# A change to a kernel

A Trainium2 kernel in Tile for eight cores. Each change is traced through the code before it is run; then its result is given, and at the end why.

## The inputs

From the reference program:

~~~python
D_MODEL = 1024
BATCH = 1
SEQ = 512
DEPTH = 1
CHUNK = 64
Q_BLOCK = 128
N_META = 16
SB_HEADS = 8
SB_HEAD_DIM = 64
GLA_HEADS = 4
GLA_HEAD_DK = 128
GLA_HEAD_DV = 256
GATE_RANK = 16
GATE_TAU = 16.0
D_FF = 2816
CONV_W = 3
N_BRANCHES = 2
EPS = 1e-6
SB_WIDTH = SB_HEADS * SB_HEAD_DIM
GLA_K_WIDTH = GLA_HEADS * GLA_HEAD_DK
GLA_V_WIDTH = GLA_HEADS * GLA_HEAD_DV
IN_WIDTHS = (SB_WIDTH, SB_WIDTH, SB_WIDTH, GLA_K_WIDTH, GLA_K_WIDTH, GLA_V_WIDTH, GLA_V_WIDTH, GATE_RANK, N_BRANCHES * D_MODEL)
IN_TOTAL = 3 * SB_WIDTH + 2 * GLA_K_WIDTH + 2 * GLA_V_WIDTH + GATE_RANK + N_BRANCHES * D_MODEL
kernel_name = "hybrid_stickbreak_gla_convffn_block"
_drawn_inputs = setup_float32
def setup_float32(seed: int = 0) -> dict:
    key = jax.random.key(0)
    ks = jax.random.split(key, 20)
    f32 = jnp.float32
    def nrm(k, shape, scale):
        return jax.random.normal(k, shape, f32) * scale
    def gain(k, n):
        return 1.0 + 0.02 * jax.random.normal(k, (DEPTH, n), f32)
    return {
        "x": nrm(ks[0], (BATCH, SEQ, D_MODEL), 1.0),
        "meta_tokens": nrm(ks[1], (N_META, D_MODEL), 1.0),
        "norm_mix_pre": gain(ks[2], D_MODEL),
        "w_in": nrm(ks[3], (DEPTH, D_MODEL, IN_TOTAL), D_MODEL ** -0.5),
        "w_gk_up": nrm(ks[4], (DEPTH, GATE_RANK, GLA_K_WIDTH), GATE_RANK ** -0.5),
        "b_gk": nrm(ks[5], (DEPTH, GLA_K_WIDTH), 0.1),
        "gla_head_norm": gain(ks[6], GLA_HEAD_DV),
        "w_sb_out": nrm(ks[7], (DEPTH, SB_WIDTH, D_MODEL), SB_WIDTH ** -0.5),
        "w_gla_out": nrm(ks[8], (DEPTH, GLA_V_WIDTH, D_MODEL), GLA_V_WIDTH ** -0.5),
        "w_o": nrm(ks[9], (DEPTH, D_MODEL, D_MODEL), D_MODEL ** -0.5),
        "norm_mix_post": gain(ks[10], D_MODEL),
        "norm_ffn_pre": gain(ks[11], D_MODEL),
        "w_ffn_up": nrm(ks[12], (DEPTH, D_MODEL, D_FF), D_MODEL ** -0.5),
        "w_ffn_gate": nrm(ks[13], (DEPTH, D_MODEL, D_FF), D_MODEL ** -0.5),
        "conv_w": nrm(ks[14], (DEPTH, CONV_W, D_FF), CONV_W ** -0.5),
        "conv_b": nrm(ks[15], (DEPTH, D_FF), 0.02),
        "w_ffn_down": nrm(ks[16], (DEPTH, D_FF, D_MODEL), D_FF ** -0.5),
        "norm_ffn_post": gain(ks[17], D_MODEL),
    }
def setup_float32(seed=0):
    import zlib
    import numpy as np
    out = dict(_drawn_inputs(seed))
    spreads = {}
    factors = {'gla_head_norm': 4.892,
     'norm_mix_post': 3.547,
     'norm_ffn_pre': 3.407,
     'conv_b': 4.79,
     'norm_ffn_post': 4.973}
    for name, (base, spread) in spreads.items():
        noise = np.random.default_rng([zlib.crc32(name.encode()), seed]).standard_normal(out[name].shape)
        drawn = base * np.exp(spread * noise) if base else spread * noise
        out[name] = __import__('jax').numpy.asarray(drawn.astype(out[name].dtype))
    for name, factor in factors.items():
        out[name] = (out[name] * factor).astype(out[name].dtype)
    return out
def setup_inputs():
    return {k: jnp.asarray(v).astype(jnp.bfloat16) for k, v in setup_float32(0).items()}
~~~

## The kernel

This version passes the check below. Lines that stand in the diff are not repeated here, as marked.

~~~python
from concourse import mybir, bass
from concourse.masks import make_identity
F = mybir.ActivationFunctionType
A = mybir.AluOpType
G = [list(range(8))]
ALL = ("core_a", "core_b", "hbm")
def input_shard_spec():
    return {
        "w_gk_up": (None, None, ("core_a", "core_b")),
        "b_gk": (None, ("core_a", "core_b")),
        "gla_head_norm": (None, "hbm"),
        "w_ffn_up": (None, None, ALL),
        "w_ffn_gate": (None, None, ALL),
        "conv_w": (None, None, ALL),
        "conv_b": (None, ALL),
    }
def kernel(tc, ins, outs):
    nc = tc.nc
    bf = mybir.dt.bfloat16
    f32 = mybir.dt.float32
    V, S, P, T = nc.vector, nc.scalar, nc.gpsimd, nc.tensor
    out = outs[0]
# ... lines 23 to 39 stand in the diff
        V.memset(negtri[:], -1.0)
        P.affine_select(out=negtri[:], in_=negtri[:], pattern=[[-1, 128]], compare_op=A.is_ge, fill=0.0, base=0, channel_multiplier=1)
        smask = sb([128, 128], bf, "smask")
        V.memset(smask[:], 0.0)
        P.affine_select(out=smask[:], in_=smask[:], pattern=[[1, 128]], compare_op=A.is_ge, fill=-1e30, base=-1, channel_multiplier=-1)
        cmask = sb([128, 128], bf, "cmask")
        V.memset(cmask[:], 1.0)
        P.affine_select(out=cmask[:], in_=cmask[:], pattern=[[1, 128]], compare_op=A.is_ge, fill=0.0, base=0, channel_multiplier=-1)
        V.memset(cmask[0:64, 64:128], 0.0)
        pairm = sb([128, 2, 64], f32, "pairm")
        V.tensor_copy(pairm[0:64, 0, :], ident[0:64, 0:64])
        V.tensor_copy(pairm[0:64, 1, :], ident[0:64, 0:64])
        V.tensor_copy(pairm[64:128, 0, :], ident[64:128, 64:128])
        V.tensor_copy(pairm[64:128, 1, :], ident[64:128, 64:128])
        epsc = sb([128, 1], f32, "epsc")
# ... lines 55 to 62 stand in the diff
            xt.append(t)
            if j == 0:
                nc.sync.dma_start(out=t[16:128, :], in_=x[0, 0:112, :])
                S.dma_start(out=t[0:16, :], in_=ins["meta_tokens"][:, :])
# ... lines 67 to 86 stand in the diff
        for nm, off, n in groups:
            wcol[nm] = (c0, n)
            c0 += n
        wsl = {}
        for nm, off, n in groups:
            if nm in ("k", "gv"):
                continue
# ... lines 94 to 111 stand in the diff
        for w, nm in ((wsb, "w_sb_out"), (wgl, "w_gla_out"), (wo, "w_o")):
            for i in range(2 if nm == "w_sb_out" else 4):
                nc.sync.dma_start(out=w[:, 2 * i:2 * i + 2, :], in_=ins[nm][0, 256 * i:256 * i + 256, :].rearrange("(k p) c -> p k c", p=128))
        wup = sb([128, 8, 352], bf, "wup")
        wga = sb([128, 8, 352], bf, "wga")
        for w, nm in ((wup, "w_ffn_up"), (wga, "w_ffn_gate")):
            for i in range(2):
                nc.sync.dma_start(out=w[:, 4 * i:4 * i + 4, :], in_=ins[nm][0, 512 * i:512 * i + 512, :].rearrange("(k p) c -> p k c", p=128))
        MT = [(0, 128), (128, 128), (256, 96)]
        crow = sb([12, 128], bf, "crow")
        V.memset(crow[:], 0.0)
        for m, (m0, mn) in enumerate(MT):
            nc.sync.dma_start(out=crow[4 * m:4 * m + 3, 0:mn], in_=ins["conv_w"][0, :, m0:m0 + mn])
            nc.sync.dma_start(out=crow[4 * m + 3:4 * m + 4, 0:mn], in_=ins["conv_b"][0:1, m0:m0 + mn])
# ... lines 126 to 132 stand in the diff
            if m < 2:
                t = sb([128, 8, 1024], bf, f"wd{m}")
                wd.append([t[:, r, :] for r in range(8)])
                for i in range(4):
                    nc.sync.dma_start(out=t[0:mn, 2 * i:2 * i + 2, :], in_=src[m0:m0 + mn, 2 * i:2 * i + 2, :])
            else:
                ts = [sb([128, 1024], bf, f"wd2_{r}", ["x0", "x1", "x2", "x3", "x4", "w_gq", "w_gk", "w_gr"][r]) for r in range(8)]
# ... lines 140 to 146 stand in the diff
            ssq = pool.tile([128, 1], f32, name="ssq", tag="ssq", bufs=5)
            S.activation(junk[0:n, :], xt[j][0:n, :], F.Square, accum_out=ssq[0:n, :])
            lg = pool.tile([128, 1], f32, name="lg", tag="lg", bufs=5)
            S.activation(lg[0:n, :], ssq[0:n, :], F.Ln, scale=1.0 / 1024, bias=epsc[0:n, :])
            rs = pool.tile([128, 1], f32, name="rs", tag="rs", bufs=5)
            S.activation(rs[0:n, :], lg[0:n, :], F.Exp, scale=-0.5)
            dg = pool.tile([128, 128], bf, name="dg", tag="dg", bufs=5)
            V.tensor_scalar(dg[0:n, 0:n], ident[0:n, 0:n], rs[0:n, :], None, A.mult)
            for hf in range(2):
                pt = ps("p", 5)
                for k in range(4):
                    T.matmul(pt[:, 128 * k:128 * k + n], lhsT=xt[j][0:n, 128 * (4 * hf + k):128 * (4 * hf + k) + 128], rhs=dg[0:n, 0:n], start=True, stop=True)
# ... lines 159 to 164 stand in the diff
                pt = ps("p", 5)
                for k in range(8):
# ... lines 167 to 180 stand in the diff
            T.matmul(pt[:, 0:tn], lhsT=gku[:], rhs=glr[:, t0:t0 + tn], start=True, stop=True)
            S.activation(sp[:, t0:t0 + tn], pt[:, 0:tn], F.Softplus, scale=-1.0, bias=nbgk[:])
        zb = [ps("z", 3) for _ in range(3)]
        ZP = [(0, 0, 512, 0, 0), (1, 128, 400, 1, 0), (0, 512, 16, 1, 400), (2, 256, 272, 2, 0), (3, 384, 144, 2, 272), (4, 512, 16, 2, 416)]
# ... lines 185 to 192 stand in the diff
                    continue
                kk = kn(j)
                diag = q0 == 128 * j
                T.matmul(zb[b][0:kk, o:o + n], lhsT=kT[:, 128 * j:128 * j + kk], rhs=qT[:, q0:q0 + n], start=(o == 0), stop=False, skip_group_check=True)
                if diag:
                    T.matmul(zb[b][0:kk, o:o + kk], lhsT=ident[0:kk, 0:kk], rhs=smask[0:kk, 0:kk], start=False, stop=False, skip_group_check=True)
            if b < 2:
                S.activation(spz[:, b, 0:BW[b]], zb[b][:, 0:BW[b]], F.Softplus)
# ... lines 201 to 215 stand in the diff
        V.tensor_copy(mid[:, 0:8], C[:, 0:512].rearrange("p (c t) -> p c t", c=8)[:, :, 31])
        V.tensor_copy(mid[:, 8:9], C[:, 519:520])
        D = sb([128, 528], f32, "D")
        V.tensor_tensor(D[:, 0:512].rearrange("p (c t) -> p c t", c=8), C[:, 0:512].rearrange("p (c t) -> p c t", c=8), mid[:, 0:8].unsqueeze(2).broadcast_to([128, 8, 64]), A.subtract)
        V.tensor_scalar(D[:, 512:528], C[:, 512:528], mid[:, 8:9], None, A.subtract)
        V.tensor_scalar(D[:], D[:], 640.0, -640.0, A.min, A.max)
        eq = sb([128, 528], f32, "eq")
        ek = sb([128, 528], f32, "ek")
        S.activation(eq[:], D[:], F.Exp, scale=-1.0 / 16)
        S.activation(ek[:], D[:], F.Exp, scale=1.0 / 16)
        dm = sb([128, 8], f32, "dm")
# ... lines 227 to 232 stand in the diff
                    continue
                kk = kn(j)
                T.matmul(zb[b][0:kk, o:o + n], lhsT=negtri[0:kk, 0:kk], rhs=spz[0:kk, b, o:o + n], start=False, stop=False, skip_group_check=True)
                for (j2, q2, n2, b2, o2) in ZP:
                    if j2 <= j:
                        continue
                    lo, hi = max(q0, q2), min(q0 + n, q2 + n2)
                    if lo >= hi:
                        continue
                    k2 = kn(j2)
                    T.matmul(zb[b][0:kk, o + lo - q0:o + hi - q0], lhsT=negone[0:k2, 0:kk], rhs=spz[0:k2, b2, o2 + lo - q2:o2 + hi - q2], start=False, stop=False, skip_group_check=True)
            if b < 2:
                S.activation(wz[:, b, 0:BW[b]], zb[b][:, 0:BW[b]], F.Exp)
# ... lines 246 to 255 stand in the diff
        ptk = ps("p", 5, [128, 512], bf)
        for j in range(4):
            T.transpose(ptk[:, 128 * j:128 * j + 128], kt[:, 128 * j:128 * j + 128], ident[:])
        V.tensor_copy(ktok[:].rearrange("p a b -> p (a b)"), ptk[:])
        pa = ps("p", 5)
        pa4 = ps("p", 5)
        for j in range(5):
            n = kn(j)
            T.matmul((pa[0:n, 128 * j:128 * j + n] if j < 4 else pa4[0:n, 0:n]), lhsT=kt[:, 128 * j:128 * j + n], rhs=qt[:, 128 * j:128 * j + n], start=True, stop=True, skip_group_check=True)
        att = sb([128, 5, 128], bf, "att")
        V.tensor_tensor(att[:, 0:4, :], pa[:].rearrange("p (a b) -> p a b", a=4), cmask[:].unsqueeze(1).broadcast_to([128, 4, 128]), A.mult)
        V.tensor_tensor(att[0:16, 4, 0:16], pa4[0:16, 0:16], cmask[0:16, 0:16], A.mult)
        U = sb([128, 8, 128], f32, "U")
        Tb = sb([128, 8, 128], bf, "Tb")
        pb = [ps("p", 5) for _ in range(2)]
        for c in range(8):
            b0 = 64 * (c % 2)
            T.matmul(pb[c % 2][:, 128 * (c // 2):128 * (c // 2) + 128], lhsT=ktok[b0:b0 + 64, c // 2, :], rhs=vt[b0:b0 + 64, c // 2, 64:192], start=True, stop=True, skip_group_check=True)
        for c in range(8):
            bc = pb[c % 2][:, 128 * (c // 2):128 * (c // 2) + 128]
            if c == 0:
                V.tensor_copy(U[:, 0, :], bc)
# ... lines 278 to 283 stand in the diff
            for (j, q0, n, b, o) in ZP:
                lo, hi = max(q0, t0), min(q0 + n, t0 + tn)
                if lo >= hi:
                    continue
                kk = kn(j)
                for cg in range(2):
                    T.matmul(po[hi_][64 * cg:64 * cg + 64, lo - t0:hi - t0], lhsT=vt[0:kk, j, 0:64], rhs=wz[0:kk, b, o + lo - q0:o + hi - q0], start=(lo == t0 and j == 0), stop=False, skip_group_check=True)
# ... lines 291 to 308 stand in the diff
        poo = [ps("p", 5) for _ in HALF]
        def pieces(c):
            a, b = 64 * c, 64 * c + (64 if c < 8 else 16)
            r = []
            for hi_, (t0, tn) in enumerate(HALF):
                lo, hi = max(a, t0), min(b, t0 + tn)
                if lo < hi:
                    r.append((hi_, lo, hi))
            return r
        for hf in range(2):
            for j in range(5):
                n = kn(j)
                t0, tn = HALF[hf]
                lo, hi = max(128 * j, t0), min(128 * j + n, t0 + tn)
                if lo < hi:
                    T.matmul(poo[hf][:, lo - t0:hi - t0], lhsT=vt[0:n, j, 64:192], rhs=att[0:n, j, lo - 128 * j:hi - 128 * j], start=(lo == t0), stop=False, skip_group_check=True)
            for c in range(1, 9):
                for hi_, lo, hi in pieces(c):
                    if hi_ != hf:
                        continue
                    t0 = HALF[hf][0]
                    T.matmul(poo[hf][:, lo - t0:hi - t0], lhsT=Tb[:, c - 1, :], rhs=qt[:, lo:hi], start=False, stop=False, skip_group_check=True)
# ... lines 331 to 362 stand in the diff
        V.tensor_copy(sbx[64:128], s2[64:128, 1])
        hss = sb([128, 4, 66], f32, "hss")
        o2 = orx[:, :, 66:132].rearrange("p (h b) t -> p b h t", b=2)
        V.tensor_tensor(hss[:], o2[:, 0], o2[:, 1], A.add)
        lnh = sb([128, 264], f32, "lnh")
        rsh = sb([128, 4, 66], f32, "rsh")
        S.activation(lnh[:], hss[:].rearrange("p a b -> p (a b)"), F.Ln, scale=1.0 / 256, bias=epsc[:])
        S.activation(rsh[:].rearrange("p a b -> p (a b)"), lnh[:], F.Exp, scale=-0.5)
        on = sb([128, 8, 66], bf, "on", "kt")
        V.tensor_tensor(on[:].rearrange("p (h b) t -> p h b t", b=2), orx[:, :, 0:66].rearrange("p (h b) t -> p h b t", b=2), rsh[:].unsqueeze(2).broadcast_to([128, 4, 2, 66]), A.mult)
        mp = sb([128, 8, 66], bf, "mp", "osq")
        psb = [ps("z", 3) for _ in range(2)]
        pgl = [ps("p", 5) for _ in range(2)]
        for hf in range(2):
            for m in range(4):
# ... lines 378 to 417 stand in the diff
            V.tensor_tensor(mg[:, sl, :], mg[:, sl, :], r1[:].unsqueeze(1).broadcast_to([128, 4, 66]), A.mult)
            V.tensor_tensor(h1[:, sl, :], mg[:, sl, :], xoT[:, sl, :], A.add)
            S.activation(hsq[:, sl, :], h1[:, sl, :], F.Square)
        r2 = chan_rstd(hsq, epsc, "b")
        for hf in range(2):
            sl = slice(4 * hf, 4 * hf + 4)
            V.tensor_tensor(hg[:, sl, :], h1[:, sl, :], g_fpre[:, sl].unsqueeze(2).broadcast_to([128, 4, 66]), A.mult)
        hs = [sb([128, 4, 64], bf, f"hs{i}") for i in range(2)]
        hh = sb([128, 8, 2], bf, "hh")
        for hf in range(2):
            sl = slice(4 * hf, 4 * hf + 4)
# ... lines 429 to 444 stand in the diff
        T.transpose(pcw[:, 0:12], crow[:], ident[0:12, 0:12])
        V.tensor_copy(cw[:].rearrange("p a b -> p (a b)"), pcw[:, 0:12])
        phal = ps("z", 3)
# ... lines 448 to 476 stand in the diff
            for r in range(8):
                for hf in range(2):
                    T.matmul(pd[64 * hf:64 * hf + 64, :], lhsT=arx[m][0:mn, r, :], rhs=wd[m][r][0:mn, 512 * hf:512 * hf + 512], start=(m == 0 and r == 0), stop=(m == 2 and r == 7), skip_group_check=True)
        jk = sb([128, 512], bf, "jk")
        fss = sb([128, 1], f32, "fss")
        S.activation(jk[:], pd[:], F.Square, accum_out=fss[:])
        fg = sb([128, 512], f32, "fg")
        V.tensor_tensor(fg[:], pd[:], gfp[:], A.mult)
        ppr = ps("z", 3)
        T.matmul(ppr[:, 0:1], lhsT=pairm[:].rearrange("p a b -> p (a b)"), rhs=fss[:], start=True, stop=True)
        fl = sb([128, 1], f32, "fl")
# ... lines 488 to 499 stand in the diff
~~~

## The check

Each version is built for the chip and then run in the instruction-level simulator with its race detector on. The run must end, and the outputs must be finite and agree with the reference within bounds. A version can fail by a data race, a semaphore race, a deadlock, NaN or inf, wrong values, a read of memory that it has not written, or a refusal by the build. The simulator fills memory that was never written with NaN and refuses most reads of bytes that still belong to an earlier tile. Tile gives a tile its slot at its first write; tiles of one tag take their slots in the order in which the code first writes them, while other ready work may be reordered; a deadlock over slots is found when the kernel is built.

## Change 1, to the kernel above

~~~diff
--- before.py
+++ after.py
@@ -23,17 +23,26 @@
     x = ins["x"]
     HALF = [(0, 272), (272, 256)]
     EPS = 1e-6
-    with tc.sbuf_pool(name="sb", bufs=1) as pool, tc.psum_pool(name="ps", bufs=1) as psum:
+    with tc.sbuf_pool(name="sb", bufs=1) as pool, tc.psum_pool(name="ps", bufs=1) as psum, nc.allow_low_precision(reason="gates are sent as bf16"), tc.manual_schedule(engines={mybir.EngineType.PE, mybir.EngineType.Activation}):
         def sb(shape, dt, name, tag=None):
             return pool.tile(shape, dt, name=name, tag=tag or name)
         def ps(tag, n, shape=None, dt=None):
             return psum.tile(shape or [128, 512], dt or f32, name=tag, tag=tag, bufs=n)
+        LNEXP = "natural_log_exp_and_others"
+        S.preload_act_table_set(LNEXP)
         pid = nc.sync.partition_id()
         hid = pid // 2
+        ones = sb([128, 128], bf, "ones")
+        V.memset(ones[:], 1.0)
+        onef = sb([128, 528], bf, "onef")
+        V.memset(onef[:], 1.0)
         ident = sb([128, 128], bf, "ident")
         make_identity(nc, ident[:])
-        ones = sb([128, 128], bf, "ones")
-        V.memset(ones[:], 1.0)
+        def warm(n, cols=512):
+            w = ps("p", 5)
+            for _ in range(n):
+                T.matmul(w[:, 0:cols], lhsT=ones[:], rhs=onef[:, 0:cols], start=True, stop=True)
+        warm(9)
         negone = sb([128, 128], bf, "negone")
         V.memset(negone[:], -1.0)
         negtri = sb([128, 128], bf, "negtri")
@@ -55,8 +64,6 @@
         V.memset(epsc[:], EPS)
         eps4 = sb([128, 1], f32, "eps4")
         V.memset(eps4[:], 4 * EPS)
-        onef = sb([128, 528], bf, "onef")
-        V.memset(onef[:], 1.0)
         xt = []
         for j in range(5):
             t = sb([128, 1024], bf, f"x{j}")
@@ -67,20 +74,14 @@
             else:
                 n = 128 if j < 4 else 16
                 nc.sync.dma_start(out=t[0:n, :], in_=x[0, 128 * j - 16:128 * j - 16 + n, :])
-        vrow = sb([26, 128], bf, "vrow")
-        vcol = sb([128, 26], f32, "vcol")
-        S.dma_start(out=vrow[0:8, :], in_=ins["norm_mix_pre"][0].rearrange("(k p) -> k p", p=128))
-        S.dma_start(out=vrow[24:25, :], in_=ins["b_gk"][0:1, :])
-        S.dma_start(out=vrow[25:26, :], in_=ins["gla_head_norm"][0:1, :])
-        S.dma_start(out=vrow[8:16, :], in_=ins["norm_mix_post"][0].rearrange("(k p) -> k p", p=128))
-        S.dma_start(out=vrow[16:24, :], in_=ins["norm_ffn_pre"][0].rearrange("(k p) -> k p", p=128))
-        pvc = ps("p", 5, [128, 512], bf)
-        T.transpose(pvc[:, 0:26], vrow[:], ident[0:26, 0:26])
-        V.tensor_copy(vcol[:], pvc[:, 0:26])
-        g_pre, g_post, g_fpre = vcol[:, 0:8], vcol[:, 8:16], vcol[:, 16:24]
+        gprow = sb([8, 128], bf, "gprow")
+        vrow = sb([18, 128], bf, "vrow")
+        S.dma_start(out=gprow[:], in_=ins["norm_mix_pre"][0].rearrange("(k p) -> k p", p=128))
+        S.dma_start(out=vrow[16:17, :], in_=ins["b_gk"][0:1, :])
+        nc.sync.dma_start(out=vrow[17:18, :], in_=ins["gla_head_norm"][0:1, :])
         win = ins["w_in"]
-        groups = [("glr", 4608, 16), ("q", 64 * pid, 64), ("k", 512 + 64 * pid, 64), ("v", 1024 + 64 * pid, 64),
-                  ("gv", 2560 + 128 * pid, 128), ("gq", 1536 + 128 * hid, 128), ("gk", 2048 + 128 * hid, 128),
+        groups = [("q", 64 * pid, 64), ("k", 512 + 64 * pid, 64), ("glr", 4608, 16), ("v", 1024 + 64 * pid, 64),
+                  ("gv", 2560 + 128 * pid, 128), ("gk", 2048 + 128 * hid, 128), ("gq", 1536 + 128 * hid, 128),
                   ("gr", 3584 + 128 * pid, 128), ("gs", 4624 + 128 * pid, 128), ("gg", 5648 + 128 * pid, 128)]
         wcol = {}
         c0 = 0
@@ -94,18 +95,18 @@
             n2 = {"q": 128, "v": 192}.get(nm, n)
             wsl[nm] = sb([128, 8, n2], bf, "w_" + nm)
         wsl["k"], wsl["gv"] = wsl["q"], wsl["v"]
+        gku = sb([16, 128], bf, "gku")
         for nm, off, n in groups:
+            if nm == "gv":
+                nc.sync.dma_start(out=gku[:], in_=ins["w_gk_up"][0])
+            if nm == "gr":
+                xo = sb([66, 1024], bf, "xo")
+                nc.sync.dma_start(out=xo[0:64, :], in_=x[0, bass.ds(64 * pid, 64), :])
+                nc.sync.dma_start(out=xo[64:66, :], in_=ins["meta_tokens"][14:16, :])
+                nc.sync.dma_start(out=vrow[0:8, :], in_=ins["norm_mix_post"][0].rearrange("(k p) -> k p", p=128))
+                nc.sync.dma_start(out=vrow[8:16, :], in_=ins["norm_ffn_pre"][0].rearrange("(k p) -> k p", p=128))
             o0 = 64 if nm in ("k", "gv") else 0
             nc.sync.dma_start(out=wsl[nm][:, :, o0:o0 + n], in_=win[0, :, bass.ds(off, n)].rearrange("(k p) c -> p k c", p=128))
-        gku = sb([16, 128], bf, "gku")
-        S.dma_start(out=gku[:], in_=ins["w_gk_up"][0])
-        nbgk = sb([128, 1], f32, "nbgk")
-        V.tensor_scalar(nbgk[:], vcol[:, 24:25], -1.0, None, A.mult)
-        hghn = sb([128, 1], f32, "hghn")
-        V.tensor_scalar(hghn[:], vcol[:, 25:26], 0.5, None, A.mult)
-        xo = sb([66, 1024], bf, "xo")
-        nc.sync.dma_start(out=xo[0:64, :], in_=x[0, bass.ds(64 * pid, 64), :])
-        S.dma_start(out=xo[64:66, :], in_=ins["meta_tokens"][14:16, :])
         wsb = sb([128, 4, 1024], bf, "wsb")
         wgl = sb([128, 8, 1024], bf, "wgl")
         wo = sb([128, 8, 1024], bf, "wo")
@@ -126,7 +127,7 @@
         cw = sb([128, 3, 4], f32, "cw")
         gfp = sb([128, 512], bf, "gfp")
         for hf in range(2):
-            S.dma_start(out=gfp[64 * hf:64 * hf + 64, :], in_=ins["norm_ffn_post"][0:1, 512 * hf:512 * hf + 512].broadcast_to([64, 512]))
+            nc.sync.dma_start(out=gfp[64 * hf:64 * hf + 64, :], in_=ins["norm_ffn_post"][0:1, 512 * hf:512 * hf + 512].broadcast_to([64, 512]))
         wd = []
         for m, (m0, mn) in enumerate(MT):
             src = ins["w_ffn_down"][0].rearrange("(r q) c -> q r c", q=352)
@@ -140,7 +141,12 @@
                 wd.append([t[:] for t in ts])
                 for r in range(8):
                     nc.sync.dma_start(out=ts[r][0:mn, :], in_=src[m0:m0 + mn, r, :])
+        pvc = ps("z", 3, [128, 512], bf)
+        T.transpose(pvc[:, 0:8], gprow[:], ident[0:8, 0:8])
+        g_pre = sb([128, 8], f32, "g_pre")
+        V.tensor_copy(g_pre[:], pvc[:, 0:8])
         hnT = sb([128, 8, 528], bf, "hnT")
+        dgs = []
         for j in range(5):
             n = 128 if j < 4 else 16
             junk = pool.tile([128, 1024], bf, name="junk", tag="junk", bufs=1)
@@ -159,6 +165,7 @@
                 V.tensor_tensor(hnT[:, 4 * hf:4 * hf + 4, 128 * j:128 * j + n],
                                 pt[:].rearrange("p (k t) -> p k t", k=4)[:, :, 0:n],
                                 g_pre[:, 4 * hf:4 * hf + 4].unsqueeze(2).broadcast_to([128, 4, n]), A.mult)
+        S.preload_act_table(F.Softplus)
         def projT(nm, m):
             res = []
             for (t0, tn) in HALF:
@@ -167,14 +174,37 @@
                     T.matmul(pt[0:m, 0:tn], lhsT=wsl[nm][:, k, 0:m], rhs=hnT[:, k, t0:t0 + tn], start=(k == 0), stop=(k == 7))
                 res.append((pt, t0, tn))
             return res
-        glr = sb([16, 528], bf, "glr")
-        for pt, t0, tn in projT("glr", 16):
-            V.tensor_copy(glr[:, t0:t0 + tn], pt[0:16, 0:tn])
         qT = sb([64, 528], bf, "qT")
         kT = sb([64, 528], bf, "kT")
         for pt, t0, tn in projT("q", 128):
             S.activation(qT[:, t0:t0 + tn], pt[0:64, 0:tn], F.Copy, scale=0.125)
             V.tensor_copy(kT[:, t0:t0 + tn], pt[64:128, 0:tn])
+        glr = sb([16, 528], bf, "glr")
+        pgr = ps("p", 5)
+        for k in range(8):
+            for i in range(4):
+                T.matmul(pgr[32 * i:32 * i + 16, 0:132], lhsT=wsl["glr"][:, k, 0:16], rhs=hnT[:, k, 132 * i:132 * i + 132], start=(k == 0), stop=(k == 7), tile_position=(0, 32 * i))
+        for i in range(4):
+            V.tensor_copy(glr[:, 132 * i:132 * i + 132], pgr[32 * i:32 * i + 16, 0:132])
+        vcol = sb([128, 18], f32, "vcol")
+        pvc = ps("z", 3, [128, 512], bf)
+        T.transpose(pvc[:, 0:18], vrow[:], ident[0:18, 0:18])
+        V.tensor_copy(vcol[:], pvc[:, 0:18])
+        g_post, g_fpre, ghn = vcol[:, 0:8], vcol[:, 8:16], vcol[:, 17:18]
+        nbgk = sb([128, 1], f32, "nbgk")
+        V.tensor_scalar(nbgk[:], vcol[:, 16:17], -1.0, None, A.mult)
+        vt = sb([128, 5, 192], bf, "vt")
+        def kn(j):
+            return 128 if j < 4 else 16
+        def vproj(js):
+            pt = ps("p", 5)
+            for u, j in enumerate(js):
+                n = kn(j)
+                for k in range(8):
+                    T.matmul(pt[0:n, 192 * u:192 * u + 192], lhsT=hnT[:, k, 128 * j:128 * j + n], rhs=wsl["v"][:, k, :], start=(k == 0), stop=(k == 7))
+            n = kn(js[0])
+            V.tensor_copy(vt[0:n, js[0]:js[0] + len(js), :], pt[0:n, 0:192 * len(js)].rearrange("p (u c) -> p u c", u=len(js)))
+        vproj((0, 1))
         sp = sb([128, 528], f32, "sp")
         for t0, tn in HALF:
             pt = ps("p", 5)
@@ -185,8 +215,6 @@
         BW = [512, 416, 432]
         spz = sb([128, 3, 512], bf, "spz")
         wz = sb([128, 3, 512], bf, "wz")
-        def kn(j):
-            return 128 if j < 4 else 16
         for b in range(3):
             for (j, q0, n, bb, o) in ZP:
                 if bb != b:
@@ -201,15 +229,9 @@
             else:
                 S.activation(spz[:, b, 0:416], zb[b][:, 0:416], F.Softplus)
                 S.activation(spz[0:16, b, 416:432], zb[b][0:16, 416:432], F.Softplus)
-        vt = sb([128, 5, 192], bf, "vt")
-        for i, js in enumerate(((0, 1), (2, 3), (4,))):
-            pt = ps("p", 5)
-            for u, j in enumerate(js):
-                n = kn(j)
-                for k in range(8):
-                    T.matmul(pt[0:n, 192 * u:192 * u + 192], lhsT=hnT[:, k, 128 * j:128 * j + n], rhs=wsl["v"][:, k, :], start=(k == 0), stop=(k == 7))
-            n = kn(js[0])
-            V.tensor_copy(vt[0:n, js[0]:js[0] + len(js), :], pt[0:n, 0:192 * len(js)].rearrange("p (u c) -> p u c", u=len(js)))
+        vproj((2, 3))
+        vproj((4,))
+        S.preload_act_table_set(LNEXP)
         C = sb([128, 528], f32, "C")
         V.tensor_tensor_scan(C[:], onef[:], sp[:], 0.0, A.mult, A.add)
         mid = sb([128, 9], f32, "mid")
@@ -227,6 +249,10 @@
         V.tensor_tensor(dm[:], mid[:, 1:9], mid[:, 0:8], A.subtract)
         en = sb([128, 8], f32, "en")
         S.activation(en[:], dm[:], F.Exp, scale=-1.0 / 16)
+        qt = sb([128, 528], bf, "qt")
+        kt = sb([128, 528], bf, "kt")
+        for pt, t0, tn in projT("gk", 128):
+            V.tensor_tensor(kt[:, t0:t0 + tn], pt[:, 0:tn], ek[:, t0:t0 + tn], A.mult)
         for b in range(3):
             for (j, q0, n, bb, o) in ZP:
                 if bb != b:
@@ -246,10 +272,6 @@
             else:
                 S.activation(wz[:, b, 0:416], zb[b][:, 0:416], F.Exp)
                 S.activation(wz[0:16, b, 416:432], zb[b][0:16, 416:432], F.Exp)
-        qt = sb([128, 528], bf, "qt")
-        kt = sb([128, 528], bf, "kt")
-        for pt, t0, tn in projT("gk", 128):
-            V.tensor_tensor(kt[:, t0:t0 + tn], pt[:, 0:tn], ek[:, t0:t0 + tn], A.mult)
         for pt, t0, tn in projT("gq", 128):
             V.scalar_tensor_tensor(qt[:, t0:t0 + tn], pt[:, 0:tn], 128.0 ** -0.5, eq[:, t0:t0 + tn], A.mult, A.mult)
         ktok = sb([128, 4, 128], bf, "ktok")
@@ -278,6 +300,18 @@
             else:
                 V.scalar_tensor_tensor(U[:, c, :], U[:, c - 1, :], en[:, c - 1:c], bc, A.mult, A.add)
             S.activation(Tb[:, c, :], U[:, c, :], F.Identity, scale=en[:, c:c + 1])
+        er = sb([128, 528], f32, "tr")
+        sr = sb([128, 528], f32, "sr")
+        for pt, t0, tn in projT("gr", 128):
+            S.activation(er[:, t0:t0 + tn], pt[:, 0:tn], F.Exp, scale=-1.0)
+            V.tensor_scalar(er[:, t0:t0 + tn], er[:, t0:t0 + tn], 1.0, None, A.add)
+            V.reciprocal(er[:, t0:t0 + tn], er[:, t0:t0 + tn])
+            V.tensor_tensor(sr[:, t0:t0 + tn], er[:, t0:t0 + tn], pt[:, 0:tn], A.mult)
+        xoT = sb([128, 8, 66], bf, "xoT")
+        pxo = ps("p", 5, [128, 8, 66], bf)
+        for k in range(8):
+            T.transpose(pxo[:, k, :], xo[:, 128 * k:128 * k + 128], ident[0:66, 0:66])
+        V.tensor_copy(xoT[:], pxo[:])
         sbs = sb([128, 8, 66], bf, "sbs")
         po = [ps("z", 3) for _ in HALF]
         for hi_, (t0, tn) in enumerate(HALF):
@@ -291,18 +325,6 @@
         V.tensor_copy(sbs[:, 0:4, 0:64], po[0][:, 16:272].rearrange("p (r t) -> p r t", r=4))
         V.tensor_copy(sbs[:, 4:8, 0:64], po[1][:, 0:256].rearrange("p (r t) -> p r t", r=4))
         V.tensor_copy(sbs[:, :, 64:66], po[0][:, 14:16].unsqueeze(1).broadcast_to([128, 8, 2]))
-        tr_ = sb([128, 528], f32, "tr")
-        sr = sb([128, 528], f32, "sr")
-        for pt, t0, tn in projT("gr", 128):
-            S.activation(tr_[:, t0:t0 + tn], pt[:, 0:tn], F.Tanh, scale=0.5)
-            V.scalar_tensor_tensor(sr[:, t0:t0 + tn], tr_[:, t0:t0 + tn], 1.0, pt[:, 0:tn], A.add, A.mult)
-        gts = sb([128, 8, 132], bf, "gts")
-        for gi, nm in enumerate(("gs", "gg")):
-            tg = sb([128, 528], f32, "tg" + nm)
-            for pt, t0, tn in projT(nm, 128):
-                S.activation(tg[:, t0:t0 + tn], pt[:, 0:tn], F.Tanh, scale=0.5)
-            V.tensor_scalar(gts[:, :, 66 * gi:66 * gi + 64], tg[:, 16:528].rearrange("p (r t) -> p r t", r=8), 1.0, None, A.add)
-            V.tensor_scalar(gts[:, :, 66 * gi + 64:66 * gi + 66], tg[:, 14:16].unsqueeze(1).broadcast_to([128, 8, 2]), 1.0, None, A.add)
         os_ = sb([128, 8, 132], bf, "os")
         osq = sb([128, 528], bf, "osq")
         CH = [(0, 0, 64)]
@@ -331,32 +353,43 @@
             t0, tn = HALF[hf]
             S.activation(osq[:, t0:t0 + tn], poo[hf][:, 0:tn], F.Square)
             x0 = 16 if hf == 0 else 0
-            V.scalar_tensor_tensor(os_[:, 4 * hf:4 * hf + 4, 0:64], poo[hf][:, x0:x0 + 256].rearrange("p (r t) -> p r t", r=4), hghn[:], sr[:, t0 + x0:t0 + x0 + 256].rearrange("p (r t) -> p r t", r=4), A.mult, A.mult)
+            V.scalar_tensor_tensor(os_[:, 4 * hf:4 * hf + 4, 0:64], poo[hf][:, x0:x0 + 256].rearrange("p (r t) -> p r t", r=4), ghn, sr[:, t0 + x0:t0 + x0 + 256].rearrange("p (r t) -> p r t", r=4), A.mult, A.mult)
             if hf == 0:
                 hal = sb([128, 2], f32, "hal")
-                V.scalar_tensor_tensor(hal[:], poo[0][:, 14:16], hghn[:], sr[:, 14:16], A.mult, A.mult)
+                V.scalar_tensor_tensor(hal[:], poo[0][:, 14:16], ghn, sr[:, 14:16], A.mult, A.mult)
                 V.tensor_copy(os_[:, :, 64:66], hal[:].unsqueeze(1).broadcast_to([128, 8, 2]))
             pss = ps("z", 3)
             T.matmul(pss[:, 0:tn], lhsT=ones[:], rhs=osq[:, t0:t0 + tn], start=True, stop=True)
             V.tensor_copy(os_[:, 4 * hf:4 * hf + 4, 66:130], pss[:, x0:x0 + 256].rearrange("p (r t) -> p r t", r=4))
             if hf == 0:
                 V.tensor_copy(os_[:, :, 130:132], pss[:, 14:16].unsqueeze(1).broadcast_to([128, 8, 2]))
-        xoT = sb([128, 8, 66], bf, "xoT")
-        pxo = ps("z", 3, [128, 8, 66], bf)
-        for k in range(8):
-            T.transpose(pxo[:, k, :], xo[:, 128 * k:128 * k + 128], ident[0:66, 0:66])
-        V.tensor_copy(xoT[:], pxo[:])
+        grx = sb([128, 8, 132], bf, "grx")
+        srx = sb([128, 8, 66], bf, "srx")
+        orx = sb([128, 8, 132], bf, "orx")
+        PAT = "R P S F -> S P R F"
         def a2a(dst, src):
             with tc.collective(replica_groups=G, shared_outs=[dst], sems=1) as cc:
                 (r,) = cc.sems
-                cc.remote_dma_broadcast_einops(dst, src, remote_sem=r, rearrange="R P S F -> S P R F")
+                cc.remote_dma_broadcast_einops(dst, src, remote_sem=r, rearrange=PAT)
                 cc.wait_inc(r, 16, acquire=[dst])
-        grx = sb([128, 8, 132], bf, "grx")
-        srx = sb([128, 8, 66], bf, "srx")
-        orx = sb([128, 8, 132], bf, "orx")
-        a2a(grx[:], gts[:])
-        a2a(srx[:], sbs[:])
-        a2a(orx[:], os_[:])
+        gts = sb([128, 8, 132], bf, "gts")
+        with tc.collective(replica_groups=G, shared_outs=[srx[:], orx[:], grx[:]], sems=3) as cc:
+            cc.remote_dma_broadcast_einops(srx[:], sbs[:], remote_sem=cc.sems[0], rearrange=PAT)
+            cc.remote_dma_broadcast_einops(orx[:], os_[:], remote_sem=cc.sems[1], rearrange=PAT)
+            cc.wait_inc(cc.sems[0], 16, acquire=[srx[:]])
+            cc.wait_inc(cc.sems[1], 16, acquire=[orx[:]])
+            for gi, nm in enumerate(("gs", "gg")):
+                eg = sb([128, 528], f32, "tg" + nm)
+                for hf, (pt, t0, tn) in enumerate(projT(nm, 128)):
+                    S.activation(eg[:, t0:t0 + tn], pt[:, 0:tn], F.Exp, scale=-1.0)
+                    V.tensor_scalar(eg[:, t0:t0 + tn], eg[:, t0:t0 + tn], 1.0, None, A.add)
+                    x0 = 16 if hf == 0 else t0
+                    V.reciprocal(gts[:, 4 * hf:4 * hf + 4, 66 * gi:66 * gi + 64], eg[:, x0:x0 + 256].rearrange("p (r t) -> p r t", r=4))
+                    if hf == 0:
+                        V.reciprocal(eg[:, 0:2], eg[:, 14:16])
+                        V.tensor_copy(gts[:, :, 66 * gi + 64:66 * gi + 66], eg[:, 0:2].unsqueeze(1).broadcast_to([128, 8, 2]))
+            cc.remote_dma_broadcast_einops(grx[:], gts[:], remote_sem=cc.sems[2], rearrange=PAT)
+            cc.wait_inc(cc.sems[2], 16, acquire=[grx[:]])
         sbx = sb([128, 4, 66], bf, "sbx")
         s2 = srx[:].rearrange("p (h b) t -> p b h t", b=2)
         V.tensor_copy(sbx[0:64], s2[0:64, 0])
@@ -378,40 +411,46 @@
                 mb = 4 * hf + m
                 for k in range(4):
                     T.matmul(psb[hf][:, 66 * m:66 * m + 66], lhsT=wsb[:, k, 128 * mb:128 * mb + 128], rhs=sbx[:, k, :], start=(k == 0), stop=(k == 3), skip_group_check=True)
-        for hf in range(2):
+        ysb = sb([128, 8, 66], bf, "ysb")
+        ygl = sb([128, 8, 66], bf, "ygl")
+        for hf in range(2):
+            S.activation(ysb[:, 4 * hf:4 * hf + 4, :], psb[hf][:, 0:264].rearrange("p (a b) -> p a b", a=4), F.Copy)
             for m in range(4):
                 mb = 4 * hf + m
                 for k in range(8):
                     T.matmul(pgl[hf][:, 66 * m:66 * m + 66], lhsT=wgl[:, k, 128 * mb:128 * mb + 128], rhs=on[:, k, :], start=(k == 0), stop=(k == 7), skip_group_check=True)
-            t1 = sb([128, 4, 66], f32, f"t1{hf}")
-            t2 = sb([128, 4, 66], f32, f"t2{hf}")
-            V.tensor_tensor(t1[:], psb[hf][:, 0:264].rearrange("p (a b) -> p a b", a=4), grx[:, 4 * hf:4 * hf + 4, 0:66], A.mult)
-            V.tensor_tensor(t2[:], pgl[hf][:, 0:264].rearrange("p (a b) -> p a b", a=4), grx[:, 4 * hf:4 * hf + 4, 66:132], A.mult)
-            V.tensor_tensor(mp[:, 4 * hf:4 * hf + 4, :], t1[:], t2[:], A.add)
+            S.activation(ygl[:, 4 * hf:4 * hf + 4, :], pgl[hf][:, 0:264].rearrange("p (a b) -> p a b", a=4), F.Copy)
+        for hf in range(2):
+            sl = slice(4 * hf, 4 * hf + 4)
+            V.tensor_tensor(ysb[:, sl, :], ysb[:, sl, :], grx[:, sl, 0:66], A.mult)
+            V.tensor_tensor(ygl[:, sl, :], ygl[:, sl, :], grx[:, sl, 66:132], A.mult)
+            V.tensor_tensor(mp[:, sl, :], ysb[:, sl, :], ygl[:, sl, :], A.add)
+        warm(4)
         pmx = [ps("p", 5) for _ in range(2)]
         msq = sb([128, 8, 66], bf, "msq", "qT")
-        mg = sb([128, 8, 66], f32, "mg", "tggs")
-        for hf in range(2):
-            for m in range(4):
-                mb = 4 * hf + m
-                for k in range(8):
-                    T.matmul(pmx[hf][:, 66 * m:66 * m + 66], lhsT=wo[:, k, 128 * mb:128 * mb + 128], rhs=mp[:, k, :], start=(k == 0), stop=(k == 7), skip_group_check=True)
-            v4 = pmx[hf][:, 0:264].rearrange("p (a b) -> p a b", a=4)
-            S.activation(msq[:, 4 * hf:4 * hf + 4, :], v4, F.Square)
-            V.tensor_tensor(mg[:, 4 * hf:4 * hf + 4, :], v4, g_post[:, 4 * hf:4 * hf + 4].unsqueeze(2).broadcast_to([128, 4, 66]), A.mult)
+        mg = sb([128, 8, 66], bf, "mg")
+        for kh in range(2):
+            for hf in range(2):
+                for m in range(4):
+                    mb = 4 * hf + m
+                    for k in range(4 * kh, 4 * kh + 4):
+                        T.matmul(pmx[hf][:, 66 * m:66 * m + 66], lhsT=wo[:, k, 128 * mb:128 * mb + 128], rhs=mp[:, k, :], start=(k == 0 and m == 0), stop=(k == 7), skip_group_check=True)
+                if kh == 1:
+                    v4 = pmx[hf][:, 0:264].rearrange("p (a b) -> p a b", a=4)
+                    S.activation(msq[:, 4 * hf:4 * hf + 4, :], v4, F.Square)
+                    V.tensor_tensor(mg[:, 4 * hf:4 * hf + 4, :], v4, g_post[:, 4 * hf:4 * hf + 4].unsqueeze(2).broadcast_to([128, 4, 66]), A.mult)
         def chan_rstd(sq, eps, nm):
             pr = ps("z", 3)
             for k in range(8):
                 T.matmul(pr[:, 0:66], lhsT=ones[:], rhs=sq[:, k, :], start=(k == 0), stop=(k == 7))
             ln = sb([128, 66], f32, "ln" + nm)
-            rr = sb([128, 66], f32, "rr" + nm)
+            rr = sb([128, 66], bf, "rr" + nm)
             S.activation(ln[:], pr[:, 0:66], F.Ln, scale=1.0 / 1024, bias=eps[:])
             S.activation(rr[:], ln[:], F.Exp, scale=-0.5)
             return rr
-        r1 = chan_rstd(msq, eps4, "a")
-        h1 = sb([128, 8, 66], f32, "h1", "sr")
-        h1b = sb([128, 8, 66], bf, "h1b", "qt")
-        hg = sb([128, 8, 66], f32, "hg", "tggg")
+        r1 = chan_rstd(msq, epsc, "a")
+        h1 = sb([128, 8, 66], bf, "h1", "qt")
+        hg = sb([128, 8, 66], bf, "hg")
         hsq = sb([128, 8, 66], bf, "hsq", "kT")
         for hf in range(2):
             sl = slice(4 * hf, 4 * hf + 4)
@@ -429,16 +468,16 @@
             V.tensor_tensor(hs[hf][:], hg[:, sl, 0:64], r2[:, 0:64].unsqueeze(1).broadcast_to([128, 4, 64]), A.mult)
         V.tensor_tensor(hh[:], hg[:, :, 64:66], r2[:, 64:66].unsqueeze(1).broadcast_to([128, 8, 2]), A.mult)
         hrx = [sb([128, 8, 4, 64], bf, f"hrx{i}", ["wz", "U"][i]) for i in range(2)]
-        for hf in range(2):
-            with tc.collective(replica_groups=G, shared_outs=[hrx[hf][:]], sems=1) as cc:
-                (r,) = cc.sems
-                cc.remote_dma_broadcast_einops(hrx[hf][:].rearrange("p r k t -> p r (k t)"), hs[hf][:].rearrange("p k t -> p (k t)"), remote_sem=r, repeat="R p f -> S p R f")
-                cc.wait_inc(r, 16, acquire=[hrx[hf][:]])
-        V.tensor_copy(h1b[:], h1[:])
+        with tc.collective(replica_groups=G, shared_outs=[hrx[0][:], hrx[1][:]], sems=2) as cc:
+            for hf in range(2):
+                cc.remote_dma_broadcast_einops(hrx[hf][:].rearrange("p r k t -> p r (k t)"), hs[hf][:].rearrange("p k t -> p (k t)"), remote_sem=cc.sems[hf], repeat="R p f -> S p R f")
+            for hf in range(2):
+                cc.wait_inc(cc.sems[hf], 16, acquire=[hrx[hf][:]])
+        S.preload_act_table(F.Gelu_apprx_tanh)
         pht = ps("z", 3, [128, 512], bf)
         for k in range(8):
             hf = k // 4
-            T.transpose(pht[64 * hf:64 * hf + 64, 128 * (k % 4):128 * (k % 4) + 128], h1b[:, k, 0:64], ident[:])
+            T.transpose(pht[64 * hf:64 * hf + 64, 128 * (k % 4):128 * (k % 4) + 128], h1[:, k, 0:64], ident[:])
         h1t = sb([128, 512], bf, "h1t")
         V.tensor_copy(h1t[:], pht[:])
         pcw = ps("z", 3, [128, 512], bf)
@@ -448,29 +487,62 @@
         for m, (m0, mn) in enumerate(MT):
             for k in range(8):
                 T.matmul(phal[0:mn, 2 * m:2 * m + 2], lhsT=wup[:, k, m0:m0 + mn], rhs=hh[:, k, :], start=(k == 0), stop=(k == 7), skip_group_check=True)
-        arx = []
-        for m, (m0, mn) in enumerate(MT):
-            pu = ps("p", 5)
-            pg = ps("p", 5)
-            for pt, w in ((pu, wup), (pg, wga)):
-                for k in range(8):
-                    T.matmul(pt[0:mn, :].rearrange("p (r t) -> p r t", r=8), lhsT=w[:, k, m0:m0 + mn], rhs=hrx[k // 4][:, :, k % 4, :], start=(k == 0), stop=(k == 7))
-            ux = pool.tile([128, 514], bf, name="ux", tag="ux", bufs=2)
-            S.activation(ux[0:mn, 2:514], pu[0:mn, :], F.Copy)
-            V.tensor_copy(ux[0:mn, 0:2], phal[0:mn, 2 * m:2 * m + 2])
+        warm(2)
+        arx = [sb([128, 8, 64], bf, f"arx{m}") for m in range(3)]
+        acs = [sb([128, 8, 64], bf, f"ac{m}") for m in range(3)]
+        V.memset(acs[2][96:128], 0.0)
+        hal = sb([128, 3, 2], f32, "uhal")
+        V.tensor_copy(hal[:].rearrange("p a b -> p (a b)"), phal[:, 0:6])
+        ges = [None] * 3
+        pgs = [None] * 3
+        def mmF(pt, w, m, ks):
+            m0, mn = MT[m]
+            for k in ks:
+                T.matmul(pt[0:mn, :].rearrange("p (r t) -> p r t", r=8), lhsT=w[:, k, m0:m0 + mn], rhs=hrx[k // 4][:, :, k % 4, :], start=(k == 0), stop=(k == 7), skip_group_check=True)
+        def conv(m, pu):
+            mn = MT[m][1]
             y = sb([128, 512], f32, "y", ["sp", "C", "D"][m])
-            V.tensor_scalar(y[0:mn, :], ux[0:mn, 0:512], cw[0:mn, m, 0:1], cw[0:mn, m, 3:4], A.mult, A.add)
-            V.scalar_tensor_tensor(y[0:mn, :], ux[0:mn, 1:513], cw[0:mn, m, 1:2], y[0:mn, :], A.mult, A.add)
-            V.scalar_tensor_tensor(y[0:mn, :], ux[0:mn, 2:514], cw[0:mn, m, 2:3], y[0:mn, :], A.mult, A.add)
-            ge = sb([128, 512], f32, "ge", ["eq", "ek", "tr"][m])
-            S.activation(ge[0:mn, :], y[0:mn, :], F.Gelu_apprx_tanh)
-            ac = sb([128, 8, 64], bf, f"ac{m}")
-            if mn < 128:
-                V.memset(ac[96:128], 0.0)
-            V.tensor_tensor(ac[0:mn].rearrange("p r t -> p (r t)"), ge[0:mn, :], pg[0:mn, :], A.mult)
-            rx = sb([128, 8, 64], bf, f"arx{m}")
-            a2a(rx[:], ac[:])
-            arx.append(rx)
+            S.activation(y[0:mn, :], pu[0:mn, :], F.Identity, scale=cw[0:mn, m, 2:3], bias=cw[0:mn, m, 3:4])
+            V.scalar_tensor_tensor(y[0:mn, 0:1], hal[0:mn, m, 1:2], cw[0:mn, m, 1:2], y[0:mn, 0:1], A.mult, A.add)
+            V.scalar_tensor_tensor(y[0:mn, 0:2], hal[0:mn, m, 0:2], cw[0:mn, m, 0:1], y[0:mn, 0:2], A.mult, A.add)
+            V.scalar_tensor_tensor(y[0:mn, 1:512], pu[0:mn, 0:511], cw[0:mn, m, 1:2], y[0:mn, 1:512], A.mult, A.add)
+            V.scalar_tensor_tensor(y[0:mn, 2:512], pu[0:mn, 0:510], cw[0:mn, m, 0:1], y[0:mn, 2:512], A.mult, A.add)
+            return y
+        def gelu(m, y):
+            mn = MT[m][1]
+            ges[m] = sb([128, 512], f32, "ge", ["eq", "ek", "tr"][m])
+            S.activation(ges[m][0:mn, :], y[0:mn, :], F.Gelu_apprx_tanh)
+        with tc.collective(replica_groups=G, shared_outs=[a[:] for a in arx], sems=3) as cc:
+            def fin(m):
+                mn = MT[m][1]
+                V.tensor_tensor(acs[m][0:mn].rearrange("p r t -> p (r t)"), ges[m][0:mn, :], pgs[m][0:mn, :], A.mult)
+                cc.remote_dma_broadcast_einops(arx[m][:], acs[m][:], remote_sem=cc.sems[m], rearrange=PAT)
+            pus = [ps("p", 5), ps("p", 5), None]
+            pgs[0] = ps("p", 5)
+            mmF(pus[0], wup, 0, range(4))
+            mmF(pgs[0], wga, 0, range(4))
+            mmF(pus[1], wup, 1, range(4))
+            mmF(pus[0], wup, 0, range(4, 8))
+            y0 = conv(0, pus[0])
+            mmF(pgs[0], wga, 0, range(4, 8))
+            gelu(0, y0)
+            fin(0)
+            mmF(pus[1], wup, 1, range(4, 8))
+            y1 = conv(1, pus[1])
+            pus[2] = ps("p", 5)
+            mmF(pus[2], wup, 2, range(8))
+            gelu(1, y1)
+            y2 = conv(2, pus[2])
+            pgs[1] = ps("p", 5)
+            mmF(pgs[1], wga, 1, range(8))
+            fin(1)
+            gelu(2, y2)
+            pgs[2] = ps("p", 5)
+            mmF(pgs[2], wga, 2, range(8))
+            fin(2)
+            S.preload_act_table_set(LNEXP)
+            for m in range(3):
+                cc.wait_inc(cc.sems[m], 16, acquire=[arx[m][:]])
         pd = ps("z", 3)
         nmm = 0
         for m, (m0, mn) in enumerate(MT):
@@ -488,12 +560,15 @@
         fr = sb([128, 1], f32, "fr")
         S.activation(fl[:], ppr[:, 0:1], F.Ln, scale=1.0 / 1024, bias=epsc[:])
         S.activation(fr[:], fl[:], F.Exp, scale=-0.5)
-        fo = sb([128, 512], bf, "fo")
-        V.scalar_tensor_tensor(fo[:], fg[:], fr[:], h1t[:], A.mult, A.add)
-        frx = sb([128, 8, 512], bf, "frx", "hnT")
-        with tc.collective(replica_groups=G, shared_outs=[frx[:]], sems=1) as cc:
-            (r,) = cc.sems
-            cc.remote_dma_broadcast_einops(frx[:], fo[:], remote_sem=r, repeat="R p f -> S p R f")
-            cc.wait_inc(r, 16, acquire=[frx[:]])
-        for hf in range(2):
-            nc.sync.dma_start(out=out[0, :, 512 * hf:512 * hf + 512].rearrange("(r t) c -> t r c", r=8), in_=frx[64 * hf:64 * hf + 64, :, :])
+        fo = [sb([128, 256], bf, f"fo{i}") for i in range(2)]
+        frx = [sb([128, 8, 256], bf, f"frx{i}", ["hnT", "y4"][i]) for i in range(2)]
+        with tc.collective(replica_groups=G, shared_outs=[a[:] for a in frx], sems=2) as cc:
+            for i in range(2):
+                sl = slice(256 * i, 256 * i + 256)
+                V.scalar_tensor_tensor(fo[i][:], fg[:, sl], fr[:], h1t[:, sl], A.mult, A.add)
+                cc.remote_dma_broadcast_einops(frx[i][:], fo[i][:], remote_sem=cc.sems[i], repeat="R p f -> S p R f")
+            for i in range(2):
+                cc.wait_inc(cc.sems[i], 16, acquire=[frx[i][:]])
+                for hf in range(2):
+                    q = nc.sync if hf == 0 else S
+                    q.dma_start(out=out[0, :, 512 * hf + 256 * i:512 * hf + 256 * i + 256].rearrange("(r t) c -> t r c", r=8), in_=frx[i][64 * hf:64 * hf + 64, :, :])
~~~

### Trace

1. The hunks in order.
 - Opening: `allow_low_precision`, a manual order for PE and Activation, `preload_act_table_set(LNEXP)`; `onef` and `ones` move up; `warm` writes a "p" bank.
 - Vectors: `vrow` [26] becomes `gprow` [8] and `vrow` [18]; DMAs move queue; `w_in` groups reorder; `gku` and `xo` load inside the loop.
 - `pvc` moves to tag "z"; `g_pre` becomes its own tile.
 - `glr` uses four column tiles in one bank; `vcol` is made later; `vproj` splits.
 - `kt` moves ahead of the second `zb` pass.
 - Tanh gates become exp, add and reciprocal; `er` takes tag "tr"; `pxo` takes "p".
 - Three all-to-alls share one collective with three semaphores.
 - `ysb`, `ygl`, `pmx` split by `kh`; `mg`, `h1`, `hg` and `rr` become bf16.
 - The two `hrx` broadcasts share a collective.
 - The FFN gets `uhal`, `mmF`, `conv`, `gelu`, `fin`, `acs`, `arx`.
 - The output is split into two `fo`/`frx` halves; `frx` takes tags "hnT" and "y4".

2. Is every row of `vrow` written? Rows 16 and 17 come from the early DMAs, 0:8 and 8:16 from the DMAs under `if nm == "gr"`. That is 18 rows, and `T.transpose(pvc[:, 0:18], vrow[:], ident[0:18, 0:18])` reads 18. `gprow` has its 8 rows from one DMA. Column meanings are consistent: 0:8 post, 8:16 ffn_pre, 16 `b_gk`, 17 head norm. Closed.

3. Does `pgr` mix accumulation groups? For k=0, i=0..3 writes partitions 0:16, 32:48, 64:80, 96:112, each with start. The Trainium skill's PSUM page gives the zero region as bank by written quadrant, so the four starts clear four separate quadrants. At k=7 all stop. The tiles differ by column only, which that page allows in one bank. The copies read exactly 16 rows and 132 columns each; 4 × 132 = 528 fills `glr`.

4. Does `pmx` lose sums with `start=(k == 0 and m == 0)`? For hf=0, kh=0: m=0, k=0 clears the bank's bits; m=1, k=0 writes columns 66:132 with clear bits and overwrites; k=1..3 add. With kh=1, k=4..7 add, and no start fires again because k is never 0. Each half has its own bank. Values hold.

5. Do the new sigmoids match? Before, tanh(x/2)+1 is twice the sigmoid, with `hghn` carrying a half and `eps4` absorbing a factor of two on the merged gates. Now 1/(1+exp(-x)) is used with `ghn` and `epsc`, so the scaling is consistent. For halves: hf=0 reads `eg[:, 16:272]`, hf=1 reads 272:528; columns 14:16 go through `eg[:, 0:2]` after the reciprocals. All were written by the Exp of the first half.

6. Can the "p" and "z" slots lock under the fixed PE order? In the FFN, `pus[0]`, `pus[1]`, `pgs[0]`, `pus[2]`, `pgs[1]` make five "p" tiles; `pgs[2]` is the sixth and needs one freed. `conv(0)` finishes `pus[0]` and `fin(0)` finishes `pgs[0]`, neither depending on `pgs[2]`. In the gates, each projection's two banks are drained by Exp alone. No cycle is visible.

7. Are the collective waits distinct? Each `remote_dma_broadcast_einops` has its own `cc.sems[i]`, and each wait is for 16 on that index. `acs[2][96:128]` is memset before its send, and `fin(2)` writes rows 0:96. So the whole [128, 8, 64] source is written.

8. Does the new conv compute the same three taps? Identity gives u[t]·w2+b. Then y[0] gains hal[1]·w1, y[0:2] gains hal[0:2]·w0, y[1:] gains u[t-1]·w1, y[2:] gains u[t-2]·w0. These are the taps of the removed `ux` version. Reads of `pu` and `y` are limited to `0:mn`, so m=2 stays in rows 0:96.

9. Who writes the bytes that `uhal` copies? The new line is `V.tensor_copy(hal[:].rearrange("p a b -> p (a b)"), phal[:, 0:6])`, 128 partitions by 6 fp32 columns. The writers are `T.matmul(phal[0:mn, 2 * m:2 * m + 2], lhsT=wup[:, k, m0:m0 + mn], ...)`.
 - m=0: mn=128, columns 0:2, rows 0:128.
 - m=1: mn=128, columns 2:4, rows 0:128.
 - m=2: `(256, 96)`, mn=96, columns 4:6, rows 0:96.
 So rows 96:128 of columns 4:6 have no matmul. Could M=96 spill into the last quadrant? The PSUM page rounds up to whole 32-partition quadrants, and 96 is exactly three, so nothing reaches row 96.

10. Could another line fill those 32 × 2 words? `phal = ps("z", 3)` is followed directly by the m loop, then `warm(2)`, which writes a "p" bank, then the memset of `acs[2]`, an SBUF tile. No memset of `phal` stands between them. The removed code read `phal[0:mn, 2 * m:2 * m + 2]`, which kept to 96 rows for m=2; that bound is gone.

11. What lies in those bytes? The "z" tag has three banks, all used earlier: `zb[0]`, `zb[1]` and `zb[2]` each have 128-row matmuls covering columns 4:6. So the words hold an older tile's data, and the check refuses most reads of bytes that still belong to an earlier tile. `hal[96:128, 2, :]` is never used later, since `conv(2)` takes `0:mn`, so values would not be harmed; the read itself remains.

12. Remaining places: `frx` halves of 256 columns are covered by the two broadcasts, and the output DMAs follow the matching wait. `hs` and `hh` are produced before use as in their printed lines. Nothing else is found.

13. Weighing: the `phal[:, 0:6]` read covers 64 words that no instruction of that tile writes, on every schedule. The other places close in the lines printed. The forecast is a refused read of stale PSUM at the `uhal` copy.

Verdict before the run: it reads memory that it has not written, or goes out of bounds (chance of passing: 7 in 100).

### Result

The version read memory that it had not written, or went out of bounds.

~~~text
concourse.bass_interp.WorkerFailure: Worker process crashed during simulation: 1 (exit code 1), 2 (exit code 1), 3 (exit code 1), 4 (exit code 1), 5 (exit code 1), 6 (exit code 1), 7 (exit code 1), 8 (exit code 1)
Worker 1 raised RuntimeError: Attempt to read data for psum tensor z_1056 (id: 58) accessed memory that's potentially conflicting with
- z_1012 (line 30, id: 55)
(The other workers' errors are in this exception's `raised`, and on stderr.)
~~~

## Trying a fix

Steps 9 to 11 found it. Counting `ps` calls in the printed lines makes `phal` id 58, so `z_1056`; `z_1012`, id 55, is the `pr` of `chan_rstd(hsq, epsc, "b")`, three "z" tiles earlier. The copy must leave out rows 96:128 of columns 4:6.

~~~diff
--- before.py
+++ after.py
@@ -493,5 +493,6 @@
         V.memset(acs[2][96:128], 0.0)
         hal = sb([128, 3, 2], f32, "uhal")
-        V.tensor_copy(hal[:].rearrange("p a b -> p (a b)"), phal[:, 0:6])
+        V.tensor_copy(hal[:, 0:2, :].rearrange("p a b -> p (a b)"), phal[:, 0:4])
+        V.tensor_copy(hal[0:96, 2, :], phal[0:96, 4:6])
         ges = [None] * 3
         pgs = [None] * 3
~~~

Both copies now read only words of `phal` that its matmuls wrote: 128 rows of columns 0:4 and 96 rows of 4:6. The unwritten part of `hal` is never read, since `conv(2)` takes `0:mn` with `mn` 96. No tile or slot is added. What remains is a fault further on, in the long shared collectives, the "y4" half of `frx` or the bf16 `mg` and `h1`, none of which the failed run reached to the end. Chance of passing: 85 in 100.

The patched version passed the check.

The run confirms that bounding the read of `phal` was enough, and that no later place fails the check; the patched version was not run on a chip. The sentence before the run that the failed run reached none of the named places to the end is too wide: `phal` depends through `hh` and `h1` on `mg` and on the first shared collective, so these were finished when the copy was refused, and only the comparison of the outputs was still missing for them. The patch cures the fault with one more copy and adds no ordering beyond it. The change keeps its parts, except that `uhal` is filled by two copies instead of one. The printed lines show no second copy that outruns its matmuls in this way.

## Why change 1 failed

The deciding rule is the check's own: most reads of bytes that still belong to an earlier tile are refused, this copy's among them, whether or not the value is used later. Before the change, the bound `0:mn` on both sides of the copy into `ux` kept each read inside the rows its matmuls had written.

By the code a chip's results would not change, since the stale words reach only `hal[96:128, 2, :]`; a chip run is not shown.

The trace in hindsight. The forecast was right, and by the right cause: steps 9, 10 and 11 decided it.

Step 5 ends with "All were written by the Exp of the first half". That holds for `eg[:, 16:272]` and columns 14:16; columns 272:528 come from the Exp of the second half, which runs before they are read.

Step 6 counts the six `pus` and `pgs` tiles rightly but leaves out the `warm(2)` bank, a "p" tile just before them; nothing reads that bank, so it is free after its own matmuls and no cycle follows. Its sentence that the gate projections are drained by Exp alone holds for `gs` and `gg`; for `gr`, the `V.tensor_tensor` into `sr` also reads `pt`.

The patched version settles the doubts on column tiles and collectives for the simulator only.

To carry over. When per-block copies bounded by `0:mn` are merged into one copy over all partitions, check that the source tile's own writers cover every row that the merged copy reads in each block's columns; a block with fewer rows is where this fails.
